# A change to a kernel

A Trainium2 kernel in Tile. Each change is traced through the code before it is run; then its result is given, and at the end why.

## The inputs

From the reference program:

~~~python
D_MODEL = 1024
BATCH = 1
SEQ = 512
DEPTH = 1
CTX_LEN = 256
GRID_W = 64
CHUNK = 64
EPS = 1e-6
GLA_HEADS = 4
GLA_DK = 64
GLA_DV = 128
GLA_INNER = GLA_HEADS * GLA_DV
GLA_RANK = 16
GLA_GATE_NORM = 16.0
SSD_HEADS = 8
SSD_P = 64
SSD_N = 64
SSD_GROUPS = 2
SSD_INNER = SSD_HEADS * SSD_P
SSD_CONV_DIM = SSD_INNER + 2 * SSD_GROUPS * SSD_N
CONV_K = 3
D_MIX = GLA_INNER + SSD_INNER
D_FF = -(-8 * D_MODEL // (3 * 256)) * 256
PROJ_SIZES = (GLA_HEADS * GLA_DK, GLA_HEADS * GLA_DK, GLA_INNER, GLA_INNER, 2 * GLA_RANK,
              SSD_INNER, SSD_CONV_DIM, 2 * SSD_HEADS)
D_IN_PROJ = sum(PROJ_SIZES)
PROJ_SPLITS = tuple(int(s) for s in np.cumsum(PROJ_SIZES)[:-1])
DEPTH_2 = 2
N_BRANCH = 4
BRANCH_WIDTH = 256
HEAD_DIM = 64
N_HEADS = BRANCH_WIDTH // HEAD_DIM
MLA_Q_RANK = 256
MLA_KV_RANK = 128
MLA_NOPE_DIM = 64
MLA_ROPE_DIM = 32
MLA_V_DIM = BRANCH_WIDTH // N_HEADS
ROPE_BASE = 10000.0
CONV_CH = BRANCH_WIDTH
CONV_WIDTH = 31
FORGET_BIAS_INIT = 3.0
TOP_K = 2
def setup_inputs(seed=0):
    out = dict(first_inputs(seed))
    for name, value in second_inputs(seed + 1).items():
        if name != "x":
            out[name + "_2"] = value
    return out
def setup_inputs(seed=0):
    import zlib
    import numpy as np
    out = dict(_drawn_inputs(seed))
    spreads = {}
    factors = {'conv_b': 4.02,
     'gla_bg_f': 2.769,
     'gla_bg_b': 2.969,
     'b_gate_2': 8.0,
     'b_forget_2': 56.232,
     'mla_q_norm_2': 8.0,
     'mla_kv_norm_2': 8.0,
     'conv_b_2': 6.546,
     'conv_ln_g_2': 7.291,
     'conv_ln_b_2': 8.0,
     'b_router_group_2': 4.623,
     'b_router_expert_2': 6.121}
    for name, (base, spread) in spreads.items():
        noise = np.random.default_rng([zlib.crc32(name.encode()), seed]).standard_normal(out[name].shape)
        drawn = base * np.exp(spread * noise) if base else spread * noise
        out[name] = jnp.asarray(drawn.astype(out[name].dtype))
    for name, factor in factors.items():
        out[name] = (out[name] * factor).astype(out[name].dtype)
    return out
~~~

## The kernel

This version passes the check below. Parts that the changes do not touch are left out, as marked.

~~~python
from contextlib import ExitStack
import numpy as np
import concourse.bass as bass
import concourse.tile as tile
from concourse import mybir
F32 = mybir.dt.float32
F32R = mybir.dt.float32r
BF = mybir.dt.bfloat16
I32 = mybir.dt.int32
AF = mybir.ActivationFunctionType
OP = mybir.AluOpType
AX = mybir.AxisListType.X
PSUM = bass.MemoryType.PSUM
DRAM = bass.MemoryType.DRAM
D = 1024
T = 512
TC = 256
TA = T + TC
NEG = -1.0e30
FF = 2816
# ... lines 21 to 26 stand in the diff
        self.parts = []
        self.n = 0
    def add(self, name, a):
        a = np.ascontiguousarray(a)
        self.at[name] = self.n
        self.parts.append(a)
        self.n += a.shape[-1]
def per_part(v):
    return np.asarray(v).reshape(-1, 128).T
def kpack(w):
    k, n = w.shape
    return w.reshape(k // 128, 128, n).transpose(1, 0, 2)
def flat(parts):
    return np.concatenate([np.ascontiguousarray(p).reshape(-1) for p in parts])
def pack(i):
    i = {k: np.asarray(v) for k, v in i.items()}
    a = {}
    a["x"] = i["x"].reshape(T, D)
    a["ctx"] = i["ctx"].reshape(TC, D)
    a["cT"] = np.ascontiguousarray(np.stack([per_part(i["c"][0]), per_part(i["c_ctx"])], axis=2))
    w = kpack(i["w_mod"][0]).reshape(128, 8, 24, 256).transpose(2, 0, 1, 3)
    a["wmod"] = np.ascontiguousarray(w).reshape(24, 128, 2048)
    wi = kpack(i["w_in"][0])
    q, k, v, r, lr, z, xbc, dt = np.split(wi, np.cumsum([256, 256, 512, 512, 32, 512, 768])[:7], axis=2)
    lrdt = np.concatenate([lr, dt], axis=2)
    units = [xbc[:, :, 0:256], xbc[:, :, 256:512], xbc[:, :, 512:768], lrdt, k, v[:, :, :256], v[:, :, 256:], q,
             r[:, :, :256], r[:, :, 256:], z[:, :, :256], z[:, :, 256:]]
    a["win"] = flat(units)
    wg = np.zeros((32, 512), np.float32)
    wg[0:16, 0:256] = i["gla_wg_f"][0]
    wg[16:32, 256:512] = i["gla_wg_b"][0]
    a["wg"] = wg
# ... lines 59 to 61 left out
    a["wff"] = flat([np.concatenate([wgt[:, :, 128 * f:128 * f + 128], wup[:, :, 128 * f:128 * f + 128]], axis=2)
                     for f in range(NFT)])
    wd = kpack(i["w_down"][0])
    a["wdn"] = flat([wd[:, 11 * s + k0:11 * s + k1, 512 * h:512 * h + 512]
                     for s in range(2) for h in range(2) for k0, k1 in ((0, 4), (4, 8), (8, 11))])
    C0, C1, C2 = consts()
    V = C1
# ... lines 69 to 71 left out
    cw = i["conv_w"][0].reshape(9, 768)
    V.add("convw", np.concatenate([per_part(cw[t]) for t in range(9)], axis=1))
# ... lines 74 to 78 left out
    V = C2
    for l in range(2):
# ... lines 81 to 84 left out
        units = [cq]
# ... lines 86 to 102 left out
        ge = np.concatenate([g("w_exp_gate").reshape(32, 8, 128, 256), g("w_exp_up").reshape(32, 8, 128, 256)], axis=3)
        a[f"weg{l}"] = np.ascontiguousarray(ge.transpose(0, 2, 1, 3)).reshape(32, 128, 4096)
        de = g("w_exp_down").reshape(32, 2, 128, 1024)
        a[f"wed{l}"] = np.ascontiguousarray(de.reshape(32, 2, 128, 2, 512).transpose(0, 2, 3, 1, 4)).reshape(32, 128, 2048)
        V.add(f"bgate{l}", per_part(g("b_gate")))
        V.add(f"cw{l}", np.concatenate([per_part(g("conv_w")[t]) for t in range(31)], axis=1))
# ... lines 109 to 115 left out
    a["pos"] = i["positions_2"].reshape(T)
    for n, c in enumerate((C0, C1, C2)):
        a[f"cst{n}"] = np.ascontiguousarray(np.concatenate(c.parts, axis=1))
    R = Cols()
# ... lines 120 to 125 left out
    for l in range(2):
        for n in ("ln1_g", "ln1_b", "ln2_g", "ln2_b"):
            R.add(f"{n}{l}", i[n + "_2"][l])
        R.add(f"br{l}", np.concatenate([i["b_router_group_2"][l], i["b_router_expert_2"][l]]))
    a["rows"] = np.concatenate(R.parts)
    return a, (C0, C1, C2), R
def consts():
    p = np.arange(128)
    r, c = p[:, None], p[None, :]
    f = np.float32
    C0, C1, C2 = Cols(), Cols(), Cols()
    C0.add("ident", (r == c).astype(f))
    C0.add("ones", np.ones((128, 128), f))
    C0.add("mnb", np.where(r >= c, 0, NEG).astype(f))
    C1.add("trif", (r <= c).astype(f))
    C1.add("trib", (r >= c).astype(f))
    C1.add("mnf", np.where(r <= c, 0, NEG).astype(f))
    C1.add("mgl", ((r < c) + 2.0 * (r == c)).astype(f))
    s = np.zeros((128, 2), f)
    for g in range(4):
        s[32 * g, 0] = 1
        s[32 * g + 1, 1] = 1
    C1.add("sel", s)
    C1.add("selb", np.repeat(s[:, :1], 128, axis=1))
# ... lines 150 to 156 stand in the diff
    C2.add("sgn", np.where(p % 32 < 16, -1.0, 1.0).reshape(128, 1).astype(f))
    return C0, C1, C2
class K:
    def __init__(self, tc, aps, out, C, R, dbg=None):
        self.tc, self.nc, self.i, self.out = tc, tc.nc, aps, out
        self.R, self.C, self.dbg = R, C, dbg
        self.ct = {}
        self.es = ExitStack()
        self.cst = self.es.enter_context(tc.tile_pool(name="cst", bufs=1))
        self.wraw = self.es.enter_context(tc.tile_pool(name="wraw", bufs=3))
        self.wsp = self.es.enter_context(tc.tile_pool(name="wsp", bufs=6))
        self.small = self.es.enter_context(tc.tile_pool(name="small", bufs=3))
        self.consts(0, self.cst)
    def dump(self, name, ap):
        if self.dbg is not None and name in self.dbg:
            self.nc.gpsimd.dma_start(self.dbg[name], ap)
    def flat_ap(self, name, off, p, n):
        t = self.i[name]
        return bass.AP(tensor=t.tensor, offset=t.offset + off, ap=[[n, p], [1, n]])
    def load(self, name, off, n):
        R = self.wraw.tile([128, 2048], F32, name="R")
        self.nc.sync.dma_start(R[:, :n], self.flat_ap(name, off, 128, n))
        return R
    def row(self, name, off, n, p=128):
        t = self.i["rows"]
        return bass.AP(tensor=t.tensor, offset=t.offset + self.R.at[name] + off, ap=[[0, p], [1, n]])
    def consts(self, n, pool):
        t = pool.tile([128, self.C[n].n], F32, name=f"ct{n}")
        self.nc.gpsimd.dma_start(t, self.i[f"cst{n}"])
        for name, a in self.C[n].at.items():
# ... lines 187 to 190 left out
    def con(self, name, n=128):
        return self.vec(name, 0, n)
    def split(self, ap, n, lo=None):
        nc = self.nc
        H = self.wsp.tile([128, 512], F32R, name="H")
        L = self.wsp.tile([128, 512], F32R, name="L")
        nc.scalar.copy(H[:, :n], ap)
        (lo or nc.vector).tensor_sub(L[:, :n], ap, H[:, :n])
        return H, L
    def mm3(self, out, aH, aL, bH, bL, first, last):
        mm = self.nc.tensor.matmul
        mm(out, aH, bH, start=first, stop=False)
        mm(out, aH, bL, start=False, stop=False)
        mm(out, aL, bH, start=False, stop=last)
    def halves(self, R, kt, w, lo=None):
# ... lines 206 to 208 left out
        for k0 in range(0, kt, hk):
            k1 = min(kt, k0 + hk)
            H, L = self.split(R[:, k0 * w:k1 * w], (k1 - k0) * w, lo and lo[k0 // hk])
# ... lines 212 to 216 left out
    def o1_s(self, ks, kt, cts, toks, alloc, evac):
        for ci, (c0, m) in enumerate(cts):
            ps = alloc(ci)
            for k in range(kt):
                H, L = ks[k]
# ... lines 222 to 227 left out
    def o2a_s(self, ks, kt, tts, alloc, evac, c0, n):
        for (xH, xL), t, to in tts:
            ps = alloc(to)
            s = slice(t * 128, t * 128 + 128)
            for k in range(kt):
                H, L = ks[k]
                self.mm3(ps[:, :n], xH[:, k, s], xL[:, k, s], H[:, c0:c0 + n], L[:, c0:c0 + n], k == 0, k == kt - 1)
            evac(to, ps)
    def o2b(self, name, off, kts, xH, xL, kbase, alloc, evac):
        ps = [alloc(tt) for tt in range(4)]
        nk = sum(kts)
        k = 0
        for n in kts:
            R = self.load(name, off, n * 512)
# ... lines 242 to 254 left out
        for _ in range(3):
# ... lines 256 to 258 left out
class Mod:
    def __init__(self, k, pool, bank):
        self.k, self.mp, self.bank = k, pool, bank
    def unit(self, u):
        k, nc = self.k, self.k.nc
        R = k.load("wmod", u * 128 * 2048, 2048)
        p = self.bank()
        Rv = R.rearrange("p (k w) -> p k w", w=256)
        for kt in range(8):
# ... lines 268 to 283 left out
    def scale(self, c0, gain, name):
# ... lines 285 to 301 left out
def block1_start(k):
    tc, nc = k.tc, k.nc
    V, A, G = nc.vector, nc.scalar, nc.gpsimd
    i = k.i
    xtp = k.xtp
    hH = xtp.tile([128, 8, T], F32R, name="xH")
    hL = xtp.tile([128, 8, T], F32R, name="xL")
    cH = xtp.tile([128, 8, TC], F32R, name="cH")
    cL = xtp.tile([128, 8, TC], F32R, name="cL")
    with ExitStack() as es:
        P = lambda name, bufs, **kw: es.enter_context(tc.tile_pool(name=name, bufs=bufs, reuse_waits="tile", **kw))
        pp = P("pp", 2, space=PSUM)
        ps = P("ps", 4, space=PSUM)
        mp, m1 = P("mod", 2), P("mod1", 1)
# ... lines 316 to 337 left out
        for kt in range(8):
            p = pp.tile([128, TA], F32, name="bk2")
            for t in range(6):
                nc.tensor.transpose(p[:, t * 128:t * 128 + 128], xin[:, t, kt * 128:kt * 128 + 128], k.con("ident"))
# ... lines 342 to 349 left out
def block1_mixer(k, hl, hc):
    tc, nc = k.tc, k.nc
    V, A, G = nc.vector, nc.scalar, nc.gpsimd
    mm = nc.tensor.matmul
    i = k.i
    ident = k.con("ident")
    with ExitStack() as es:
        P = lambda name, bufs, **kw: es.enter_context(tc.tile_pool(name=name, bufs=bufs, reuse_waits="tile", **kw))
# ... lines 358 to 361 left out
        def nxt(n):
            nonlocal off
            R = k.load("win", off, 8 * n)
# ... lines 365 to 384 left out
        with ExitStack() as e2:
            P2 = lambda name, bufs, **kw: e2.enter_context(tc.tile_pool(name=name, bufs=bufs, reuse_waits="tile", **kw))
            pp = P2("pp", 2, space=PSUM)
            ps = P2("ps", 4, space=PSUM)
# ... lines 389 to 391 left out
            ep = P2("ep", 1)
            wg = ep.tile([32, 512], F32, name="wg")
# ... lines 394 to 397 left out
            def conv_ev(ft, p):
# ... lines 399 to 409 left out
                E = V
                w = lambda t: k.vec("convw", 6 * t + ft)
                for t in range(9):
                    src = xp[:, t // 3:t // 3 + 8, t % 3:t % 3 + 64]
# ... lines 414 to 417 left out
                if ctxp:
                    for t in range(3):
                        src = xc[:, t:t + 256]
# ... lines 421 to 517 left out
            rt = k.xtp.tile([128, 4, 512], F32, name="rt", tag="cH")
# ... lines 519 to 524 left out
        ps = P("ps", 1, space=PSUM)
# ... lines 526 to 598 left out
        pv = rb()
# ... lines 600 to 605 left out
        with tc.If(rv > 0):
            with tc.For_i(0, 128, 1) as it:
# ... lines 608 to 618 left out
                for ft in range(2):
                    for c in range(4):
# ... lines 621 to 630 left out
                        t1 = two.tile([128, 2], F32, name="gt1")
# ... lines 632 to 659 left out
        for c in range(4):
            cur, nx = (c + 1) % 2, c % 2
            cs = slice(c * 128, c * 128 + 128)
            py = ps.tile([128, 512], F32, name="py")
# ... lines 664 to 678 left out
            for g in range(2):
                E = []
# ... lines 681 to 727 left out
        oH = k.xtp.tile([128, 8, T], F32R, name="xH")
        oL = k.xtp.tile([128, 8, T], F32R, name="xL")
        for kt in range(8):
            p = rb()
            src = rt if kt < 4 else zt
            c0 = 128 * (kt % 4)
# ... lines 734 to 739 left out
def block1_tail(k, oH, oL):
    tc, nc = k.tc, k.nc
    V, A, G = nc.vector, nc.scalar, nc.gpsimd
    i = k.i
    xr = k.xr = k.es.enter_context(tc.tile_pool(name="xrp", bufs=1, side="right", reuse_waits="tile")).tile([128, 4, D], F32, name="xr")
    with ExitStack() as es:
        P = lambda name, bufs, **kw: es.enter_context(tc.tile_pool(name=name, bufs=bufs, reuse_waits="tile", **kw))
        ps = P("ps", 8, space=PSUM)
        one, two = P("one", 1), P("two", 2)
        bank = lambda *_: ps.tile([128, 512], F32, name="bk")
        ident = k.con("ident")
# ... lines 751 to 757 left out
        def evac(half, first=True, last=True):
# ... lines 759 to 793 left out
        fH = k.xtp.tile([128, 8, T], F32R, name="xH")
        fL = k.xtp.tile([128, 8, T], F32R, name="xL")
        xa = k.xtp.tile([128, 2, D], F32, name="xa", tag="cH")
        xb = k.xtp.tile([128, 2, D], F32, name="xb", tag="cL")
# ... lines 798 to 800 left out
        for kt in range(8):
# ... lines 802 to 809 left out
        for s in range(2):
            uH = one.tile([128, 11, T], F32R, name="uH")
            uL = one.tile([128, 11, T], F32R, name="uL")
            for f in range(11):
                R = k.load("wff", (11 * s + f) * 128 * 2048, 2048)
                got = {}
                def ev(ci, p, f=f, got=got):
# ... lines 817 to 820 left out
                    else:
                        h = two.tile([128, T], F32, name="hh")
                        V.tensor_tensor(h, got["g"], p, op=OP.mult)
                        A.copy(uH[:, f], h)
# ... lines 825 to 828 left out
        M5 = one.tile([128, D], F32, name="M5", tag="M")
        md.rowvec([20, 21, 22, 23], "nffnp", M5)
        residual(M5)
        k.dump("xb1", xr)
class LN:
    def __init__(self, k, g, b):
        self.k, self.g, self.b = k, g, b
        self.st = {}
    def half(self, t, h):
        k = self.k
        if t not in self.st:
            self.st[t] = k.small.tile([128, 2, 6], F32, name="bst", bufs=4)
        k.nc.vector.bn_stats(self.st[t][:, h], k.xr[:, t, 512 * h:512 * h + 512])
    def finish(self, t):
        k, nc = self.k, self.k.nc
        V, A, G = nc.vector, nc.scalar, nc.gpsimd
        small = lambda name, n=1: k.small.tile([128, n], F32, name=name, bufs=4)
        mv, v, r, n = small("bmv", 2), small("lnv"), small("lnr"), small("lnn")
        V.bn_aggr(mv, self.st.pop(t))
        V.tensor_scalar(v, mv[:, 1:2], 1e-5, None, op0=OP.add)
        k.rsqrt(r, v, 1)
        V.scalar_tensor_tensor(n, mv[:, 0:1], -1.0, r, op0=OP.mult, op1=OP.mult)
        for h in range(2):
            x = k.xr[:, t, 512 * h:512 * h + 512]
            A.activation(x, x, AF.Identity, bias=n, scale=r)
            V.tensor_mul(x, x, self.g[h])
            G.tensor_add(x, x, self.b[h])
def rope_tables(k):
    nc = k.nc
    V, A, G = nc.vector, nc.scalar, nc.gpsimd
# ... lines 859 to 864 stand in the diff
        a = p.tile([128, T], F32, name="ra")
        n = p.tile([128, T], F32, name="rn")
        V.tensor_copy(a, pi)
        V.tensor_scalar(a, a, k.con("invf", 1), None, op0=OP.mult)
        V.tensor_scalar(n, a, float(1.0 / (2 * np.pi)), 12582912.0, op0=OP.mult, op1=OP.add)
        V.tensor_scalar(n, n, 12582912.0, None, op0=OP.subtract)
        rem = 2 * np.pi
        for bits in (8, 8, 8, 24):
            e = np.floor(np.log2(rem)) + 1 - bits
            c = np.floor(rem / 2.0 ** e) * 2.0 ** e if bits < 24 else float(np.float32(rem))
            V.scalar_tensor_tensor(a, n, -float(c), a, op0=OP.mult, op1=OP.add)
            rem -= c
# ... lines 877 to 879 left out
        V.tensor_scalar(sin, sin, k.con("sgn", 1), None, op0=OP.mult)
        V.tensor_scalar(a, a, float(np.pi / 2), None, op0=OP.add)
        V.tensor_scalar(n, a, float(np.pi), None, op0=OP.is_gt)
        V.scalar_tensor_tensor(a, n, -float(2 * np.pi), a, op0=OP.mult, op1=OP.add)
# ... lines 884 to 886 left out
def transposed_split(k, bank, xH, xL):
    nc = k.nc
    for t in range(4):
        for h in range(2):
            p = bank()
            for c in range(4):
                nc.tensor.transpose(p[:, 128 * c:128 * c + 128], k.xr[:, t, 512 * h + 128 * c:512 * h + 128 * c + 128],
                                    k.con("ident"))
            pv = p.rearrange("p (c t) -> p c t", c=4)
            o = slice(4 * h, 4 * h + 4), slice(128 * t, 128 * t + 128)
            nc.scalar.copy(xH[:, o[0], o[1]], pv)
            nc.vector.tensor_sub(xL[:, o[0], o[1]], pv, xH[:, o[0], o[1]])
def layer_mix(k, l):
    tc, nc = k.tc, k.nc
    V, A, G = nc.vector, nc.scalar, nc.gpsimd
    mm = nc.tensor.matmul
    i, xr = k.i, k.xr
    ident = k.con("ident")
    with ExitStack() as es:
        P = lambda name, bufs, **kw: es.enter_context(tc.tile_pool(name=name, bufs=bufs, reuse_waits="tile", **kw))
        es_a = ExitStack()
        pa = P("pa", 1, space=PSUM)
        bank = lambda *_: pa.tile([128, 512], F32, name="bk", bufs=3)
        pbank = lambda *_: pa.tile([128, 512], F32, name="pj")
        abank = lambda *_: pa.tile([128, 512], F32, name="sc", bufs=2)
# ... lines 912 to 916 left out
        xtp, s1 = P("xt2", 1, side="right"), P("s1", 1)
        xH = xtp.tile([128, 8, T], F32R, name="xH")
        xL = xtp.tile([128, 8, T], F32R, name="xL")
# ... lines 920 to 927 left out
        def nxt(n):
            nonlocal off
            R = k.load(f"win{l}", off, 8 * n)
# ... lines 931 to 934 left out
        hb = s1.tile([128, 32], F32, name="hb")
        V.tensor_scalar(hb, k.vec(f"bgate{l}", 0, 32), 0.5, None, op0=OP.mult)
        cw = s1.tile([128, 62], F32, name="cw")
# ... lines 938 to 946 left out
        pA = es_a.enter_context(tc.tile_pool(name="pA", bufs=1, reuse_waits="tile"))
# ... lines 948 to 970 left out
        def conv(n):
            while taps and n:
                n -= 1
                f, t = taps.pop(0)
                src, w = hp[:, f, t:t + 512], cw[:, 2 * t + f:2 * t + f + 1]
# ... lines 976 to 979 left out
        R = nxt(196)
# ... lines 981 to 1012 left out
        A.activation(fa[fr], krf[fr], AF.Abs, bias=bfc)
        A.activation(fa[fr], fa[fr], AF.Exp, scale=-1.0)
        A.activation(fa[fr], fa[fr], AF.Ln, bias=1.0)
        V.tensor_scalar(fm[fr], krf[fr], bfc, 0.0, op0=OP.add, op1=OP.min)
        V.tensor_sub(fa[fr], fa[fr], fm[fr])
        G.memset(one[fr], 1.0)
        V.tensor_tensor_scan(fx[fr], one[fr], fa[fr], 0.0, op0=OP.mult, op1=OP.add)
        V.tensor_copy(fx[0:4], fx[fr])
        R = k.load(f"mla{l}", 0, 1536)
        conv(8)
        qt, kt = k.big([4, 512]), k.big([4, 512])
# ... lines 1024 to 1064 left out
        pv = pbank()
# ... lines 1066 to 1084 left out
        def gates(n):
# ... lines 1086 to 1093 left out
            for d in range(4):
                R = k.load(f"wgt{l}", (4 * b + d) * 128 * 2048, 2048)
                k.o1(R, 8, 256, cts, lat, bank, gev(d))
            return tg
        def branch(n, tg, yH, yL):
# ... lines 1099 to 1108 left out
            for h in range(2):
                R = k.load(f"wbr{l}", (2 * b + h) * 128 * 1024, 1024)
                k.o1(R, 2, 512, [(128 * c, 128) for c in range(4)], [((yH, yL), 0, T, 0)], pbank, pev(4 * h))
        def attend(kind, q, kk, v, scale, yH, yL, osc):
            for pr_ in range(2):
                for qt in range(4):
# ... lines 1115 to 1117 left out
                    mx = k.small.tile([128, 2], F32, name="amx")
# ... lines 1119 to 1159 left out
                    A.activation(yH[:, pr_, qs], o[:, 0:128], AF.Copy, scale=osc)
                    V.scalar_tensor_tensor(yL[:, pr_, qs], o[:, 0:128], osc, yH[:, pr_, qs], op0=OP.mult, op1=OP.subtract)
        aH, aL = yst()
        attend("mla", qh, kh, mv, 96.0 ** -0.5, aH, aL, 1.0)
        k.dump(f"ya{l}", aH.bitcast(F32))
        branch(2, gates(2), ysH, ysL)
        fxq = qkv(k.big([4, 256]))
# ... lines 1167 to 1172 left out
        k.dump(f"yd{l}", dH.bitcast(F32))
        branch(1, gates(1), bH, bL)
        branch(3, gates(3), dH, dL)
        mH = xtp.tile([128, 8, T], F32R, name="mH", tag="xH")
        mL = xtp.tile([128, 8, T], F32R, name="mL", tag="xL")
        for kt in range(8):
            m = (mb if kt > 3 else ma)[:, kt % 4]
            A.copy(mH[:, kt], m)
# ... lines 1181 to 1185 left out
        ln = LN(k, lg, lb)
        def oev(c):
            def f(t, p):
                m = tgt()
                A.activation(m[:, :256], p[:, :256], AF.Copy, scale=0.5)
                s = xr[:, t, 256 * c:256 * c + 256]
                V.scalar_tensor_tensor(s, s, ALPHA, m[:, :256], op0=OP.mult, op1=OP.add)
                if c % 2:
                    ln.half(t, c // 2)
                if c == 3:
                    ln.finish(t)
            return f
        for c in range(4):
            R = k.load(f"wo{l}", c * 128 * 2048, 2048)
            k.o2a(R, 8, 256, [((mH, mL), t, t) for t in range(4)], bank, oev(c))
        k.dump(f"xm{l}", xr)
def layer_moe(k, l):
    tc, nc = k.tc, k.nc
    V, A, G = nc.vector, nc.scalar, nc.gpsimd
# ... lines 1205 to 1247 stand in the diff
            V.scalar_tensor_tensor(oh, oh, -100.0, it[:, None, 0:n].to_broadcast([128, 4, n]), op0=OP.mult, op1=OP.add)
            mi = rt([4], "mi")
# ... lines 1250 to 1366 stand in the diff
            hH = ep.tile([128, 2, 128], F32R, name="hH")
            hL = ep.tile([128, 2, 128], F32R, name="hL")
# ... lines 1369 to 1433 stand in the diff
                nc.sync.dma_start(k.out[128 * t:128 * t + 128], xr[:, t])
        k.dump(f"xo{l}", xr)
def body(tc, aps, out, C, R, dbg=None):
    k = K(tc, aps, out, C, R, dbg)
# ... lines 1438 to 1444 stand in the diff
                k.consts(1, k.c1p)
                hl, hc = block1_start(k)
                oH, oL = block1_mixer(k, hl, hc)
                block1_tail(k, oH, oL)
        else:
            k.xr = k.es.enter_context(tc.tile_pool(name="xrp", bufs=1, side="right", reuse_waits="tile")).tile([128, 4, D], F32, name="xr")
            nc.sync.dma_start(k.xr, aps["x1"].rearrange("(t p) d -> p t d", p=128))
        k.c2 = k.es.enter_context(tc.tile_pool(name="c2", bufs=1, reuse_waits="tile"))
        k.consts(2, k.c2)
        rope_tables(k)
        bp = k.es.enter_context(tc.tile_pool(name="big", bufs=8, reuse_waits="tile"))
        k.big = lambda shape, dt=F32: bp.tile([128] + shape, dt, name="B", tag="B")
        for l in range(2):
            layer_mix(k, l)
            layer_moe(k, l)
def kernel(**inputs):
    import concourse.bacc as bacc
    from concourse.bass_utils import run_bass_kernel_spmd
    arrays, C, R = pack(inputs)
    nc = bacc.Bacc("TRN2", target_bir_lowering=False, num_devices=1)
    aps, dram = {}, {}
    for name, a in arrays.items():
        dram[f"in_{name}_dram"] = a
        aps[name] = nc.dram_tensor(f"in_{name}_dram", a.shape, mybir.dt.from_np(a.dtype), kind="ExternalInput").ap()
    out = nc.dram_tensor("out_0_dram", (T, D), F32, kind="ExternalOutput").ap()
# ... lines 1470 to 1472 left out
    return r.results[0]["out_0_dram"].reshape(1, T, D)
~~~

## The check

Each version is built for the chip and then run in the instruction-level simulator with its race detector on. The run must end, and the outputs must be finite and agree with the reference within bounds. A version can fail by a data race, a semaphore race, a deadlock, NaN or inf, wrong values, a read of memory that it has not written, or a refusal by the build. The simulator fills memory that was never written with NaN and refuses most reads of bytes that still belong to an earlier tile. Tile gives a tile its slot at its first write; tiles of one tag take their slots in the order in which the code first writes them, while other ready work may be reordered; a deadlock over slots is found when the kernel is built. The race detector takes semaphore waits and drains, with what follows from them, as order. Queue order serves between TensorE's matmuls and transposes, except in the row-tile case below; on another engine it does not order a compute instruction's write after an earlier compute instruction's read, whatever the distance. It also counts as data races, when nothing orders them, two engines on one PSUM bank and 32-partition quadrant, reads included; two matmuls from different row tiles of one tiling mode into one bank and quadrant; and two Pool instructions in which different Q7 cores both read or both write the same 16 partitions, the cores being counted from each operand's start partition. A wait on an engine's compute instruction covers its earlier compute instructions. Most reads of SBUF or PSUM bytes last written under another tensor's name are refused, padding included.

## Change 1, to the kernel above

~~~diff
--- before.py
+++ after.py
@@ -21,6 +21,7 @@
 NFT = FF // 128
 ORDER = (2, 0, 1, 3)
 ALPHA = 4.0 ** 0.25
+NS = 30
 class Cols:
     def __init__(self):
         self.at = {}
@@ -150,7 +151,7 @@
     C1.add("hm", np.stack([(p < 64), (p >= 64)], axis=1).astype(f))
     C2.add("strict", np.where(r > c, 0, NEG).astype(f))
     C2.add("stri", (r < c).astype(f))
-    C2.add("iota", np.broadcast_to(c, (128, 128)).astype(f))
+    C2.add("iota", np.broadcast_to(np.arange(256), (128, 256)).astype(f))
     C2.add("pid", r.astype(f))
     inv = f(10000.0) ** (-np.arange(16, dtype=f) / f(16))
     C2.add("invf", inv[p % 16].reshape(128, 1).astype(f))
@@ -859,6 +860,12 @@
     cos = k.c2.tile([128, T], F32, name="cos")
     sin = k.c2.tile([128, T], F32, name="sin")
     with k.tc.tile_pool(name="rope", bufs=1, reuse_waits="tile") as p:
+        zero = p.tile([128, 512], F32, name="zero")
+        G.memset(zero, 0.0)
+        for yd in k.yd:
+            for n in range(2):
+                G.dma_start(yd[T * n:T * n + T].rearrange("(p a) (b d) -> p (a b) d", p=128, d=512),
+                            zero[:, None, :].to_broadcast([128, 8, 512]))
         pi = p.tile([128, T], I32, name="pi")
         t = k.i["pos"]
         G.dma_start(pi, bass.AP(tensor=t.tensor, offset=t.offset, ap=[[0, 128], [1, T]]))
@@ -1205,43 +1212,52 @@
     mm = nc.tensor.matmul
     i, xr = k.i, k.xr
     ident = k.con("ident")
-    xd, yd = k.xd[l], k.yd[l]
+    yd = k.yd[l]
+    units = 0
+    def raw(src):
+        nonlocal units
+        n = units % 11
+        units += 1
+        R = k.big([2048]) if n < 8 else k.wraw.tile([128, 2048], F32, name="R")
+        nc.sync.dma_start(R, src)
+        return R
     with ExitStack() as es:
         P = lambda name, bufs, **kw: es.enter_context(tc.tile_pool(name=name, bufs=bufs, reuse_waits="tile", **kw))
-        mr = P("mraw", 2)
-        ep = P("ep", 2)
         s1 = P("m1", 1)
         pp = P("mps", 1, space=PSUM)
         gb = lambda: pp.tile([128, 512], F32, name="gb", bufs=2)
         db = lambda: pp.tile([128, 512], F32, name="db", bufs=2)
         xb = lambda: pp.tile([128, 512], F32, name="xb", bufs=3)
         hb = lambda: pp.tile([128, 512], F32, name="hb")
-        wr = s1.tile([128, 8, 36], F32, name="wr")
+        XS = s1.tile([128, 8, 2 * T], F32, name="XS")
+        wr = k.wsp.tile([128, 512], F32, name="wr", tag="L")[:, :288].rearrange("p (k n) -> p k n", n=36)
         nc.scalar.dma_start(wr, i[f"wr{l}"])
         br = s1.tile([128, 36], F32, name="br")
         nc.scalar.dma_start(br, k.row(f"br{l}", 0, 36))
         L = s1.tile([128, 4, 36], F32, name="L")
+        ex = ExitStack()
+        px = ex.enter_context(tc.tile_pool(name="mx", bufs=1, reuse_waits="tile"))
+        xH = px.tile([128, 4, D], F32R, name="xH")
+        xL = px.tile([128, 4, D], F32R, name="xL")
         for t in range(4):
-            nc.scalar.dma_start(xd[128 * t:128 * t + 128], xr[:, t])
-            xT = ep.tile([128, 8, 128], F32, name="xT", tag="xT", bufs=1)
             pl = gb()
             for h in range(2):
                 p = xb()
                 for c in range(4):
                     nc.tensor.transpose(p[:, 128 * c:128 * c + 128], xr[:, t, 512 * h + 128 * c:512 * h + 128 * c + 128], ident)
-                (A.copy if h else V.tensor_copy)(xT[:, 4 * h:4 * h + 4], p.rearrange("p (c t) -> p c t", c=4))
-            for kt in range(8):
-                mm(pl[:36, 0:128], wr[:, kt], xT[:, kt], start=kt == 0, stop=kt == 7)
-            lT = ep.tile([128, 128], F32, name="lT", bufs=1)
-            A.copy(lT[:36], pl[:36, 0:128])
-            p = hb()
-            nc.tensor.transpose(p[:, 0:36], lT[:36], ident[:36, :36])
-            V.tensor_add(L[:, t], p[:, 0:36], br)
-        for t in range(4):
-            G.tensor_scalar(xr[:, t], xr[:, t], ALPHA, None, op0=OP.mult)
+                xT = k.wsp.tile([128, 4, 128], F32, name="xT", tag="L")
+                (A.copy if h else V.tensor_copy)(xT, p.rearrange("p (c t) -> p c t", c=4))
+                for c in range(4):
+                    kt = 4 * h + c
+                    mm(pl[:, :36], xT[:, c], wr[:, kt], start=kt == 0, stop=kt == 7)
+            V.tensor_add(L[:, t], pl[:, :36], br)
+            for h in range(2):
+                s = slice(512 * h, 512 * h + 512)
+                A.copy(xH[:, t, s], xr[:, t, s])
+                (V if t == 3 and h else G).tensor_sub(xL[:, t, s], xr[:, t, s], xH[:, t, s])
         rt = lambda shape, name: s1.tile([128] + shape, F32, name=name)
         k.dump(f"L{l}", L)
-        it = k.con("iota")
+        it = k.con("iota", 256)
         def first(vals, n, oh, mx):
             V.reduce_max(mx, vals, axis=AX)
             V.tensor_tensor(oh, vals, mx[:, :, None].to_broadcast([128, 4, n]), op=OP.is_ge)
@@ -1250,117 +1266,146 @@
             V.tensor_reduce(mi, oh, axis=AX, op=OP.min)
             V.tensor_tensor(oh, oh, mi[:, :, None].to_broadcast([128, 4, n]), op=OP.is_equal)
         bc = lambda a, n: a[:, :, None].to_broadcast([128, 4, n])
-        tid, tid2 = rt([4], "tid"), rt([4], "tid2")
-        G.tensor_scalar(tid, it[:, 0:4], 128.0, k.con("pid", 1), op0=OP.mult, op1=OP.add)
-        G.tensor_scalar(tid, tid, 1.0, None, op0=OP.add)
-        G.tensor_scalar(tid2, tid, 512.0, None, op0=OP.add)
         og, gm = rt([4, 4], "og"), rt([4], "gm")
         first(L[:, :, 0:4], 4, og, gm)
-        pe = rt([4, 4, 8], "pe")
-        V.tensor_tensor(pe, L[:, :, 4:36].rearrange("p t (g e) -> p t g e", e=8),
-                        og[:, :, :, None].to_broadcast([128, 4, 4, 8]), op=OP.mult)
-        se = rt([4, 8], "se")
-        V.reduce_sum(se, pe.rearrange("p t g e -> p t e g"), axis=AX)
-        oh = [rt([4, 8], "oh0"), rt([4, 8], "oh1")]
+        gn = rt([4, 4], "gn")
+        V.tensor_scalar(gn, og, -NEG, NEG, op0=OP.mult, op1=OP.add)
+        tmp = k.wsp.tile([128, 4, 4, 32], F32, name="tmp", tag="L")
+        se, Mb = tmp[:, 2], tmp[:, 3]
+        V.tensor_tensor(se.rearrange("p t (g e) -> p t g e", e=8), L[:, :, 4:36].rearrange("p t (g e) -> p t g e", e=8),
+                        gn[:, :, :, None].to_broadcast([128, 4, 4, 8]), op=OP.add)
         m1, m2 = rt([4], "m1"), rt([4], "m2")
         M = [rt([4, 32], "M0"), rt([4, 32], "M1")]
+        first(se, 32, M[0], m1)
+        V.scalar_tensor_tensor(se, M[0], 2 * NEG, se, op0=OP.mult, op1=OP.add)
+        first(se, 32, M[1], m2)
+        V.tensor_add(Mb, M[0], M[1])
+        p = gb()
+        mm(p[:, 0:128], k.con("stri"), Mb.rearrange("p t e -> p (t e)"), start=True, stop=False)
+        for t in range(3):
+            mm(p[:, 32 * t + 32:128], k.con("ones"), Mb[:, t:t + 1].to_broadcast([128, 3 - t, 32]), start=False, stop=t == 2)
+        for t in range(4):
+            mm(p[:, 128:160], k.con("ones"), Mb[:, t], start=t == 0, stop=t == 3)
+        cnt, st, sw = rt([32], "cnt"), rt([32], "st"), rt([32], "sw")
+        wi = s1.tile([128, 32], I32, name="wi")
+        V.tensor_copy(cnt, p[:, 128:160])
+        V.tensor_tensor_scan(st, k.con("ones", 32), cnt, 0.0, op0=OP.mult, op1=OP.add)
+        V.tensor_sub(st, st, cnt)
+        rk, sj, pos, wx = ([rt([4], f"{n}{j}") for j in range(2)] for n in ("rk", "sj", "ps", "wx"))
+        tm = [tmp[:, 0], tmp[:, 1]]
+        stb = st[:, None, :].to_broadcast([128, 4, 32])
+        pv = p[:, 0:128].rearrange("p (t e) -> p t e", e=32)
+        for j in range(2):
+            V.tensor_tensor(tm[j], pv, M[j], op=OP.mult)
+            V.reduce_sum(rk[j], tm[j], axis=AX)
+            V.tensor_tensor(tm[j], stb, M[j], op=OP.mult)
+            V.reduce_sum(sj[j], tm[j], axis=AX)
+            V.tensor_add(pos[j], rk[j], sj[j])
+        for c in range(4):
+            S = [k.wsp.tile([128, 2, 256], F32R, name="S", tag="H") for _ in range(2)]
+            for t in range(4):
+                s = S[t // 2][:, t % 2]
+                V.tensor_scalar(s, it, pos[0][:, t:t + 1], None, op0=OP.is_equal)
+                V.scalar_tensor_tensor(s, it, pos[1][:, t:t + 1], s, op0=OP.is_equal, op1=OP.add)
+            if c < 3:
+                for j in range(2):
+                    V.tensor_scalar(pos[j], pos[j], -256.0, None, op0=OP.add)
+            for d2 in range(4):
+                p = xb()
+                for d in range(2):
+                    ds = slice(256 * d2 + 128 * d, 256 * d2 + 128 * d + 128)
+                    for t in range(4):
+                        mm(p[:, 256 * d:256 * d + 256], xH[:, t, ds], S[t // 2][:, t % 2], start=t == 0, stop=False)
+                    for t in range(4):
+                        mm(p[:, 256 * d:256 * d + 256], xL[:, t, ds], S[t // 2][:, t % 2], start=False, stop=t == 3)
+                (A.copy if d2 % 2 else V.tensor_copy)(XS[:, 2 * d2:2 * d2 + 2, 256 * c:256 * c + 256],
+                                                      p.rearrange("p (a n) -> p a n", a=2))
+        for j in range(2):
+            V.tensor_add(pos[j], rk[j], sj[j])
+        ex.close()
+        ep = P("ep", 2)
+        def window():
+            V.tensor_scalar(sw, st, 2.0 * T - 128, None, op0=OP.min)
+            V.tensor_copy(wi, sw)
+        window()
+        wsj = rt([4], "wsj")
+        bad = rt([4], "bad")
+        def places():
+            for j in range(2):
+                V.tensor_scalar(wsj, sj[j], 2.0 * T - 128, None, op0=OP.min)
+                V.tensor_sub(wx[j], pos[j], wsj)
+                V.tensor_scalar(bad, rk[j], 0.0, None, op0=OP.is_lt)
+                V.scalar_tensor_tensor(bad, rk[j], 128.0, bad, op0=OP.is_ge, op1=OP.add)
+                V.scalar_tensor_tensor(wx[j], bad, 1000.0, wx[j], op0=OP.mult, op1=OP.add)
+        tid = rt([4], "tid")
+        V.tensor_scalar(tid, it[:, 0:4], 128.0, k.con("pid", 1), op0=OP.mult, op1=OP.add)
+        V.tensor_scalar(tid, tid, 1.0, None, op0=OP.add)
+        V.tensor_sub(m2, m2, m1)
+        A.activation(m2, m2, AF.Exp)
+        V.tensor_tensor(gn, L[:, :, 0:4], bc(gm, 4), op=OP.subtract)
+        A.activation(gn, gn, AF.Exp)
+        gp = rt([4], "gp")
+        V.reduce_sum(gp, gn, axis=AX)
+        V.tensor_scalar(m1, m2, 1.0, None, op0=OP.add)
+        V.tensor_mul(m1, m1, gp)
+        wk = rt([4], "wk")
+        V.reciprocal(wk, m1)
         rhs = [rt([4, 2, 32], "rhs0"), rt([4, 2, 32], "rhs1")]
         for j in range(2):
-            first(se, 8, oh[j], m2 if j else m1)
+            V.tensor_tensor(rhs[j][:, :, 0], M[j], bc(tid, 32), op=OP.mult)
+            V.tensor_tensor(rhs[j][:, :, 1], M[j], bc(wk, 32), op=OP.mult)
             if j == 0:
-                V.scalar_tensor_tensor(se, oh[0], NEG, se, op0=OP.mult, op1=OP.add)
-            V.tensor_tensor(M[j].rearrange("p t (g e) -> p t g e", e=8), og[:, :, :, None].to_broadcast([128, 4, 4, 8]),
-                            oh[j][:, :, None, :].to_broadcast([128, 4, 4, 8]), op=OP.mult)
-            G.tensor_tensor(rhs[j][:, :, 0], M[j], bc(tid, 32), op=OP.mult)
-            G.tensor_tensor(rhs[j][:, :, 1], M[j], bc(tid2 if j else tid, 32), op=OP.mult)
-        Cx = rt([5, 32], "Cx")
-        Mb = rt([4, 32], "Mb")
-        V.tensor_add(Mb, M[0], M[1])
-        V.memset(Cx[:, 0], 0.0)
-        for t in range(4):
-            V.tensor_add(Cx[:, t + 1], Cx[:, t], Mb[:, t])
-        p = gb()
-        mm(p[:, 0:128], k.con("stri"), Mb.rearrange("p t e -> p (t e)"), start=True, stop=False)
-        mm(p[:, 0:128], k.con("ones"), Cx[:, 0:4].rearrange("p t e -> p (t e)"), start=False, stop=True)
-        mm(p[:, 128:160], k.con("ones"), Cx[:, 4], start=True, stop=True)
-        rk = [rt([4], "rk0"), rt([4], "rk1")]
-        for j in range(2):
-            tm = rt([4, 32], "rtm")
-            V.tensor_tensor(tm, p[:, 0:128].rearrange("p (t e) -> p t e", e=32), M[j], op=OP.mult)
-            V.reduce_sum(rk[j], tm, axis=AX)
-        ws = rt([32], "ws")
-        wk = [rt([4], "w0"), rt([4], "w1")]
-        wv = [rt([4, 32], "wv0"), rt([4, 32], "wv1")]
-        ix = [s1.tile([128, 32], I32, name=f"ix{j}") for j in range(2)]
-        def weights():
-            V.tensor_sub(m2, m2, m1)
-            A.activation(m2, m2, AF.Exp)
-            ge, gp = rt([4, 4], "ge"), rt([4], "gp")
-            V.tensor_tensor(ge, L[:, :, 0:4], bc(gm, 4), op=OP.subtract)
-            A.activation(ge, ge, AF.Exp)
-            V.reduce_sum(gp, ge, axis=AX)
-            V.tensor_scalar(m1, m2, 1.0, None, op0=OP.add)
-            V.tensor_mul(m1, m1, gp)
-            V.reciprocal(wk[0], m1)
-            V.tensor_mul(wk[1], wk[0], m2)
-            for j in range(2):
-                V.tensor_tensor(wv[j], M[j], bc(wk[j], 32), op=OP.mult)
-        def tables(w=None):
-            p, q = gb(), hb()
-            Rs = {}
-            Ra = ep.tile([128, 8, 128], F32, name="Ra", tag="xT", bufs=1)
-            for j in range(2):
-                for t in range(4):
-                    R = Rs[j, t] = Ra[:, 4 * j + t]
-                    V.tensor_scalar(R, it, rk[j][:, t:t + 1], None, op0=OP.is_equal)
-            for n, (a, R) in enumerate(Rs.items()):
-                mm(p[:, :64], R, rhs[a[0]][:, a[1]].rearrange("p a e -> p (a e)"), start=n == 0, stop=n == 7)
-            for j in range(2):
-                z = ep.tile([128, 32], F32, name="z")
-                V.tensor_scalar(z, p[:, 32 * j:32 * j + 32], 0.0, 99999.0, op0=OP.is_equal, op1=OP.mult)
-                V.scalar_tensor_tensor(ix[j], p[:, 32 * j:32 * j + 32], -1.0, z, op0=OP.add, op1=OP.add)
-            if w:
-                w()
-            for n, (a, R) in enumerate(Rs.items()):
-                mm(q[:, :32], R, wv[a[0]][:, a[1]], start=n == 0, stop=n == 7)
-            V.tensor_copy(ws, q[:, :32])
-        tables(weights)
+                V.tensor_scalar(tid, tid, float(T), None, op0=OP.add)
+                V.tensor_mul(wk, wk, m2)
+        ix = s1.tile([128, 32], I32, name="ix")
+        tk = [rt([32], "tk0"), rt([32], "tk1")]
+        ws, z = rt([32], "ws"), rt([32], "z")
+        def tables():
+            places()
+            q = hb()
+            for n in range(8):
+                j, t = n // 4, n % 4
+                R = k.wsp.tile([128, 128], F32, name="Rt", tag="L")
+                V.tensor_scalar(R, it[:, 0:128], wx[j][:, t:t + 1], None, op0=OP.is_equal)
+                mm(q[:, :64], R, rhs[j][:, t].rearrange("p a e -> p (a e)"), start=n == 0, stop=n == 7)
+            V.tensor_copy(ws, q[:, 32:64])
+            V.tensor_scalar(z, q[:, 0:32], 0.0, 99999.0, op0=OP.is_equal, op1=OP.mult)
+            V.scalar_tensor_tensor(tk[0], q[:, 0:32], -1.0, z, op0=OP.add, op1=OP.add)
+            V.tensor_copy(ix, tk[0])
+            V.tensor_scalar(z, tk[0], float(T), -float(T), op0=OP.is_ge, op1=OP.mult)
+            V.tensor_add(tk[0], tk[0], z)
+            V.tensor_scalar(tk[1], tk[0], -256.0, None, op0=OP.add)
+        tables()
         k.dump(f"ws{l}", ws)
         mc = rt([4], "mc")
-        V.reduce_max(mc[:, 0:1], p[:, 128:160], axis=AX)
+        V.reduce_max(mc[:, 0:1], cnt, axis=AX)
         for n in (1, 2, 3):
             V.tensor_scalar(mc[:, n:n + 1], mc[:, 0:1], 128.0 * n, None, op0=OP.is_gt)
         nx = s1.tile([128, 1], I32, name="nx")
         V.reduce_sum(mc[:, 0:1], mc[:, 1:4], axis=AX)
         V.tensor_copy(nx, mc[:, 0:1])
-        xe = [s1.tile([128, D], F32, name=f"xe{j}") for j in range(2)]
-        for t in xe:
-            G.memset(t, 0.0)
-        def up(n, wg, i0):
-            x = xe[n % 2]
-            G.indirect_dma_start(out=x, out_offset=None, in_=xd, in_offset=bass.IndirectOffsetOnAxis(ap=i0, axis=0),
-                                 bounds_check=T - 1, oob_is_err=False)
+        def at(ap):
+            E = mybir.EngineType
+            v = nc.values_load(ap, engines=(E.Activation, E.DVE, E.Pool), min_val=0, max_val=2 * T - 128,
+                               skip_runtime_bounds_check_because="bounded by the minimum taken above")
+            return bass.ds(v, 128)
+        def up(wg, w):
             eH = ep.tile([128, 8, 128], F32R, name="eH")
             eL = ep.tile([128, 8, 128], F32R, name="eL")
             for h in range(2):
-                p = xb()
-                for c in range(4):
-                    kt = 4 * h + c
-                    nc.tensor.transpose(p[:, 128 * c:128 * c + 128], x[:, 128 * kt:128 * kt + 128], ident)
-                pv = p.rearrange("p (c t) -> p c t", c=4)
-                A.copy(eH[:, 4 * h:4 * h + 4], pv)
-                V.tensor_sub(eL[:, 4 * h:4 * h + 4], pv, eH[:, 4 * h:4 * h + 4])
+                s = slice(4 * h, 4 * h + 4)
+                A.copy(eH[:, s], XS[:, s, w])
+                (G if h else V).tensor_sub(eL[:, s], XS[:, s, w], eH[:, s])
             pgu = gb()
             for u in range(2):
                 for j, (H, L) in enumerate(k.halves(wg[u], 4, 512, (V, V, G, V) if u else (V, G, V, V))):
                     kt = 4 * u + j
                     k.mm3(pgu, eH[:, kt], eL[:, kt], H, L, kt == 0, kt == 7)
             s = ep.tile([128, 256], F32, name="es")
-            h = ep.tile([128, 256], F32, name="eh")
             A.activation(s, pgu[:, 0:256], AF.Silu)
-            V.tensor_tensor(h, s, pgu[:, 256:512], op=OP.mult)
-            return h
-        def down(h, wd, i1, w):
+            V.tensor_tensor(s, s, pgu[:, 256:512], op=OP.mult)
+            return s
+        def down(h, wd):
             p = hb()
             for c in range(2):
                 nc.tensor.transpose(p[:, 128 * c:128 * c + 128], h[:, 128 * c:128 * c + 128], ident)
@@ -1369,65 +1414,92 @@
             pv = p[:, :256].rearrange("p (c t) -> p c t", c=2)
             A.copy(hH, pv)
             V.tensor_sub(hL, pv, hH)
-            y = ep.tile([128, D], F32, name="ey")
             pd = [db(), db()]
             for n, (H, L) in enumerate(k.halves(wd, 4, 512, (V, G, V, V))):
                 c = n % 2
                 k.mm3(pd[n // 2], hH[:, c], hL[:, c], H, L, c == 0, c == 1)
+            return pd
+        def scatter(pd, e):
+            y = ep.tile([128, D], F32, name="ey")
+            w = ws[:, e:e + 1]
             A.activation(y[:, :512], pd[0], AF.Copy, scale=w)
             V.tensor_scalar(y[:, 512:], pd[1], w, None, op0=OP.mult)
-            G.indirect_dma_start(out=yd, out_offset=bass.IndirectOffsetOnAxis(ap=i1, axis=0), in_=y, in_offset=None,
-                                 bounds_check=2 * T - 1, oob_is_err=False)
-        units = 0
-        def raw(src):
-            nonlocal units
-            n = units % 13
-            units += 1
-            if n < 8:
-                R = k.big([2048])
+            G.indirect_dma_start(out=yd, out_offset=bass.IndirectOffsetOnAxis(ap=ix[:, e:e + 1], axis=0), in_=y,
+                                 in_offset=None, bounds_check=2 * T - 1, oob_is_err=False)
+        def keep(pd, w, t0, t1):
+            y = k.big([2, 2, 512], F32R)
+            for h in range(2):
+                A.activation(y[:, 0, h], pd[h], AF.Copy, scale=w)
+                V.scalar_tensor_tensor(y[:, 1, h], pd[h], w, y[:, 0, h], op0=OP.mult, op1=OP.subtract)
+            ST = ep.tile([128, 512], F32R, name="ST", tag="ey")
+            V.tensor_scalar(ST[:, 0:256], it, t0, None, op0=OP.is_equal)
+            V.tensor_scalar(ST[:, 256:512], it, t1, None, op0=OP.is_equal)
+            return ST, y
+        def combine(kept, done=None):
+            for t in range(4):
+                for h in range(2):
+                    p = xb()
+                    n = 2 * len(kept)
+                    for a, (ST, y) in enumerate(kept):
+                        for b in range(2):
+                            mm(p, ST[:, 128 * t:128 * t + 128], y[:, b, h], start=a + b == 0, stop=2 * a + b == n - 1)
+                    x = xr[:, t, 512 * h:512 * h + 512]
+                    V.tensor_add(x, x, p)
+                    if done:
+                        done(t, h)
+        weg, wed = i[f"weg{l}"], i[f"wed{l}"]
+        kept = []
+        def finish(e, h, wd):
+            pd = down(h, wd)
+            if e < NS:
+                scatter(pd, e)
             else:
-                R = (k.wraw if n < 11 else mr).tile([128, 2048], F32, name="R")
-            nc.sync.dma_start(R, src)
-            return R
-        weg, wed = i[f"weg{l}"], i[f"wed{l}"]
+                kept.append(keep(pd, ws[:, e:e + 1], tk[0][:, e:e + 1], tk[1][:, e:e + 1]))
+            if e == NS - 1:
+                for t in range(4):
+                    ya = k.big([2, D])
+                    for j in range(2):
+                        G.dma_start(ya[:, j], yd[T * j + 128 * t:T * j + 128 * t + 128])
+                    x = xr[:, t]
+                    V.scalar_tensor_tensor(x, x, ALPHA, ya[:, 0], op0=OP.mult, op1=OP.add)
+                    V.tensor_add(x, x, ya[:, 1])
         later = None
         for e in range(32):
-            if e == 29:
+            if e == 30:
                 lgb = k.big([2, D])
                 nc.scalar.dma_start(lgb[:, 0], k.row(f"ln2_g{l}", 0, D))
                 nc.scalar.dma_start(lgb[:, 1], k.row(f"ln2_b{l}", 0, D))
             wg = [raw(weg[e][:, 2048 * u:2048 * u + 2048]) for u in range(2)]
             wd = raw(wed[e])
-            h = up(e, wg, ix[0][:, e:e + 1])
+            h = up(wg, at(wi[0:1, e:e + 1]) if e else slice(0, 128))
             if later:
-                down(*later)
-            later = h, wd, ix[1][:, e:e + 1], ws[:, e:e + 1]
-        down(*later)
+                finish(*later)
+            later = e, h, wd
+        finish(*later)
+        combine(kept)
         rv = nc.values_load(nx[0:1, 0:1], min_val=0, max_val=3)
         with tc.If(rv > 0):
             with tc.For_i(0, rv, 1):
                 for j in range(2):
                     V.tensor_scalar(rk[j], rk[j], -128.0, None, op0=OP.add)
+                    V.tensor_scalar(sj[j], sj[j], 128.0, None, op0=OP.add)
+                V.tensor_scalar(st, st, 128.0, None, op0=OP.add)
+                window()
                 tables()
                 with tc.For_i(0, 32, 1) as ev:
                     de = bass.ds(ev, 1)
-                    c0 = s1.tile([128, 2], I32, name="c0")
-                    c1 = s1.tile([128, 1], F32, name="c1")
-                    for j in range(2):
-                        V.tensor_copy(c0[:, j:j + 1], ix[j][:, de])
-                    V.tensor_copy(c1, ws[:, de])
+                    c0 = s1.tile([128, 1], I32, name="c0")
+                    cw = s1.tile([128, 3], F32, name="cw")
+                    V.tensor_copy(c0, wi[:, de])
+                    for n, a in enumerate((ws, tk[0], tk[1])):
+                        V.tensor_copy(cw[:, n:n + 1], a[:, de])
                     wg = [raw(weg[de, :, 2048 * u:2048 * u + 2048].rearrange("o p n -> (o p) n")) for u in range(2)]
                     wd = raw(wed[de].rearrange("o p n -> (o p) n"))
-                    down(up(0, wg, c0[:, 0:1]), wd, c0[:, 1:2], c1)
+                    pd = down(up(wg, at(c0[0:1, 0:1])), wd)
+                    combine([keep(pd, cw[:, 0:1], cw[:, 1:2], cw[:, 2:3])])
         ln = LN(k, [lgb[:, 0, :512], lgb[:, 0, 512:]], [lgb[:, 1, :512], lgb[:, 1, 512:]])
         for t in range(4):
-            ya = k.big([2, D])
-            for j in range(2):
-                (nc.scalar if j else nc.sync).dma_start(ya[:, j], yd[T * j + 128 * t:T * j + 128 * t + 128])
-            for h, c0, c1, E in ((0, 0, 512, V), (1, 512, 1024, G)):
-                x = xr[:, t, c0:c1]
-                V.tensor_add(x, x, ya[:, 0, c0:c1])
-                E.tensor_add(x, x, ya[:, 1, c0:c1])
+            for h in range(2):
                 ln.half(t, h)
             ln.finish(t)
             if l == 1:
@@ -1438,7 +1510,6 @@
     nc = k.nc
     with k.es:
         dp = k.es.enter_context(tc.tile_pool(name="dp", bufs=1, space=DRAM))
-        k.xd = [dp.tile([T, D], F32, name=f"xd{l}") for l in range(2)]
         k.yd = [dp.tile([2 * T, D], F32, name=f"yd{l}") for l in range(2)]
         if aps.get("x1") is None:
             with tc.tile_pool(name="xtp", bufs=1) as k.xtp, tc.tile_pool(name="c1", bufs=1) as k.c1p:
~~~

### Trace

1. Hunks in order.
- `NS = 30`; `iota` grows to 256 columns.
- `rope_tables`: tile `zero`, four GpSimd DMAs zero both `yd`.
- `layer_moe` head: `xd`, `mraw` dropped; `raw` cycles 11 units (8 `big`, 3 `wraw`); `XS` [128,8,1024] in `m1`; `wr`, `xT` on `wsp` tag "L"; pool `mx` with `xH`, `xL`; logits computed directly in `gb`.
- Routing: `tmp` on tag "L", rank/count matmuls in one `gb` bank, scan, `S` on tag "H", gather matmuls into `xb`, `ep` opened after `ex.close()`, `tables` on `hb`, `at`, `up` with register slices.
- `down` returns `pd`; new `scatter`, `keep` (tag "B", `ST` on tag "ey"), `combine`; `ya` loads move into expert 29's `finish`; `lgb` at e == 30.
- `body`: `xd` removed.

2. Zeroing DMA. Destination `(p a) (b d) -> p (a b) d` on 512×1024: a = 4, b = 2, shape [128,8,512], each element named once. The source repeats with step 0; the Trainium skill, "DMA: Bandwidth & Descriptors", allows a repeating source and forbids only a repeating destination. `G.memset(zero)` is the first write. The DMA and later scatters use the same `yd` tile, so Tile orders them.

3. Tag "L" (6 slots). `wr` lives through the routing loop; `xT` is allocated 8 times, each released after four matmuls. `tmp` is 512 fp32, the tag's size. `tmp` quarters: 2 written by the `se` add, 3 by `Mb`, 0 and 1 by `tm[j]` before `reduce_sum`. Its last read precedes `tables`. `Rt` tiles die after one matmul. At most about three live; no cycle.

4. Router accumulation. `pl[:, :36]`, start at kt 0, stop at kt 7; the interleaved transposes go to `xb`, other banks. `xT[:, c]` is [d, token], `wr[:, kt]` [d, 36]: output [token, 36]. PSUM: gb 2 + db 2 + xb 3 + hb 1 = 8 banks.

5. Selection. `gn` is 0 for the chosen group, −1e30 elsewhere. `first` with n = 32: `oh*-100 + iota` gives minimum idx−100, unique. Masking adds −2e30, finite. Second pick lies in the chosen group. `L` is shadowed only inside `up`.

6. Rank bank. Does a second `start=True` spoil the first group? `stri` writes columns 0:128 with start; t = 0,1,2 add into 32:128, 64:128, 96:128, widths 96, 64, 32 matching `[3-t, 32]`. The count group starts afterwards at 128:160. The Trainium skill, "PSUM — Partial Sum Buffer", says the start flag clears bits, not data, and the first group has ended. Readers `cnt` and `pv` are all VectorE with one PSUM input. The same holds for the two d groups in each gather bank: sequential, each opened by its own start, one reader engine per tile.

7. Positions. `st` = exclusive prefix of `cnt`, total 1024; `pos = rk + sj` is a permutation of 0..1023. c = 0 matches 0..255; after three shifts of −256, c = 3 matches 768..1023. `pos` is restored after the loop. `XS[:, 2*d2:2*d2+2, 256c:256c+256]` over d2, c = 0..3 covers all of `XS`. `S` takes 2 of 6 "H" slots per trip.

8. Windows. `sw = min(st, 896)`; window w..w+127 ≤ 1023, in bounds. `wx = pos − min(sj,896)`: unclamped it equals `rk`; clamped it is at most 1023−896 = 127. Expert 0 has st = 0, matching `slice(0,128)`. Overflow pass: `rk−128`, `sj+128`, `st+128` keep `wx` consistent; `bad` pushes finished tokens past 127 (pos − wsj ≥ −128·3, plus 1000). Two tokens of different experts can share a row of `q`, but `rhs` separates them by expert column. Rows of other experts get weight 0 and index −1+99999 = 99998, skipped by `bounds_check`.

9. Indices. j = 0: tid−1 = token; j = 1: token+512. `tk[0]` subtracts 512 when ≥ 512; 99998 becomes 99486, matching no iota value. `ST[:, 0:256]` covers tokens 0..255, `ST[:, 256:512]` 256..511. `q` (hb) is read only by VectorE.

10. Residual. ALPHA is applied once in `finish` at e = 29: `x*ALPHA + ya0 + ya1`; `yd` rows of experts 30, 31 and of overflow tokens are the zeros of step 2, then `combine` adds them. The router and `xH/xL` read `xr` earlier. Each layer has its own `yd`. Values close.

11. Tag "B" (8 slots), last trips. Unit n = units % 11, three per expert. e = 29: 87, 88, 89 → n 10, 0, 1 (wraw, B, B). e = 30: `lgb` (B), 90–92 → n 2, 3, 4 (B). Then `finish(29)`: four `ya`. e = 31: 93–95 → n 5, 6, 7 (B); `finish(30)`: y30; `finish(31)`: y31. Order of first writes: wd29, lgb, 90, 91, 92, ya0–3, 93, 94, 95, y30, y31. At ya0: live lgb, 92, possibly 90, 91, wd29; each `ya` frees after two VectorE ops. 93–95 wait behind ya3, which waits on scatter 29, which of the tiles listed needs only wd29. At y30: lgb, 92, 93, 94, 95, y30 = 6. At y31: lgb, 95, y30, y31. Inside the `If`: units 96–98 → n 8, 9, 10, all three `wraw` slots, plus one y and `lgb`. Whether `layer_mix` holds a "B" tile across is not fully shown; the passing version also cycled 8. No cycle.

12. Tag "ey" (2 slots). Scatter `y` tiles free after their DMA; ST30 and ST31 take both until `combine`; no third request comes before it. `db`: pd30 is read by `keep` before `down(31)` needs the two slots. In `keep`, `pd[h]` is read by ScalarE then VectorE; the second reads `y[:,0,h]`, a true dependency. In `combine` the group starts at a+b = 0 and stops at 3 (or 1).

13. Register slices. `wi` is written by `window()` before the 31 `values_load`s and rewritten in the loop behind the `If` boundary. GpSimd reads `XS`, `eH` in SBUF only, same partitions. 31 loads on three engines could strain registers if hoisted; the Trainium skill does not say how many exist. `c0` is rewritten per inner trip across a back-edge barrier. The passing code's fp32r writers include GpSimd `tensor_sub` through `lo`, and `is_equal` into F32R holds 0/1 exactly.

14. Space, KiB per partition. Persistent: wraw 24, wsp 24, big 64, xr 16, cos/sin 4, ct0 1.5, ct2 about 2.5 (part of it left out), small about 1: roughly 137. `m1`: XS 32, plus L 0.6, M 1, rhs 2, about ten [32] tiles 1.3, small tiles about 1: about 38. With `mx` 32: about 207. With `ep` after `mx` closes: eH 8, eL 8, es 2, hH/hL 4, ey 8 = 30: about 205. The Trainium skill, "SBUF — State Buffer", gives about 208 usable. The margin is near 1 KiB, but `small` tags and C2 entries sit in omitted lines, so the byte total cannot be formed. The printed lines do not show an overflow; `wr`, `xT`, `tmp`, `S`, `Rt` borrow existing slots and `mraw` (16) is gone.

15. Weighing. No fault is certain from the printed lines. The open risks are a build refusal on space (step 14) or registers (step 13). The riskiest new access is the read of `yd` rows that no scatter writes, closed by the zeroing `G.dma_start(yd[T*n:T*n+T]...)`; next, `XS[:, s, w]`, bounded by `min(st, 896)`. The forecast is a pass, with a build refusal as the likeliest alternative.

Verdict before the run: it passes the check (chance of passing: 60 in 100).

### Result

The version passed the check.

## Why change 1 passed

A near version deadlocked:

~~~text
DeadlockException: Deadlock detected!
Tile H_15320 (needed by I-15222, BassTileConditionalBlock from kernel.py::1480) is waiting for a slot of tag 'H' (without tag= or offset=, a tile's tag is its name) of pool 'wsp' (bufs=6); only 2 of that tag's slots are held (by ST_15160, ST_15205), but this control-flow block can't start until as many are free as its body uses.
If the tiles on a line above must be live at the same time, raise bufs= for their tag or give some of them another tag.
  line 1541, in kernel: with tile.TileContext(nc, schedule_with_timeline_sim=True) as tc:
~~~

From that version to this one:

~~~diff
--- before.py
+++ after.py
@@ -1432,5 +1432,5 @@
                 A.activation(y[:, 0, h], pd[h], AF.Copy, scale=w)
                 V.scalar_tensor_tensor(y[:, 1, h], pd[h], w, y[:, 0, h], op0=OP.mult, op1=OP.subtract)
-            ST = k.wsp.tile([128, 512], F32R, name="ST", tag="H")
+            ST = ep.tile([128, 512], F32R, name="ST", tag="ey")
             V.tensor_scalar(ST[:, 0:256], it, t0, None, op0=OP.is_equal)
             V.tensor_scalar(ST[:, 256:512], it, t1, None, op0=OP.is_equal)
@@ -1477,4 +1477,5 @@
             later = e, h, wd
         finish(*later)
+        combine(kept)
         rv = nc.values_load(nx[0:1, 0:1], min_val=0, max_val=3)
         with tc.If(rv > 0):
@@ -1498,11 +1499,10 @@
                     combine([keep(pd, cw[:, 0:1], cw[:, 1:2], cw[:, 2:3])])
         ln = LN(k, [lgb[:, 0, :512], lgb[:, 0, 512:]], [lgb[:, 1, :512], lgb[:, 1, 512:]])
-        def done(t, h):
-            ln.half(t, h)
-            if h:
-                ln.finish(t)
-                if l == 1:
-                    nc.sync.dma_start(k.out[128 * t:128 * t + 128], xr[:, t])
-        combine(kept, done)
+        for t in range(4):
+            for h in range(2):
+                ln.half(t, h)
+            ln.finish(t)
+            if l == 1:
+                nc.sync.dma_start(k.out[128 * t:128 * t + 128], xr[:, t])
         k.dump(f"xo{l}", xr)
 def body(tc, aps, out, C, R, dbg=None):
~~~

The tight place is the entry to `tc.If(rv > 0)`. The deciding rule comes from the near version's message, not from a skill page: a control-flow block "can't start until as many are free as its body uses".

There, `keep` took `ST` from tag "H" of `wsp` (6 slots). The tiles `ST_15160` and `ST_15205`, likely those of experts 30 and 31, had their last reader in `combine(kept, done)`, placed after the `If`. That left 6 − 2 = 4 slots. By the message this is too few for the body, which draws "H" through `k.halves` and `keep`. The block waited for slots that only code behind it could release.

Here `combine(kept)` stands before `rv = nc.values_load(...)`. Both `ST` and both kept `y` tiles have their last read before the block, and of these tags only `lgb` crosses it, one of 8 "B" slots.

`ST` now sits on tag "ey" (2 slots), and both are held until `combine(kept)`. Moving the tag alone would likely shift the deadlock to "ey", since the body's `keep` asks for one; moving `combine` alone might have sufficed (neither run). The simulator pass settles nothing about the chip.

The trace in hindsight. Step 12 came closest: "ST30 and ST31 take both until `combine`". It never says that `combine(kept)` precedes the `If`. Step 11 assumes that release silently, and no step counts "H" at block entry.

False steps:
- Step 5, "`L` is shadowed only inside `up`": `down` also binds `(H, L)`. This is harmless.
- Step 14, "ct2 about 2.5": the printed entries already give 128+128+256+3+2×(32+62) = 703 columns, 2.75 KiB.

Step 3 leaves out the "L" tiles of `split`. Steps 11 and 14 rested on left-out lines, and step 13 left the register count open. The pass settles the space and register doubts for the build.

To carry over. When a change keeps tiles alive for a reader later in the code, check whether a `tc.If` lies between the write and the last read. If so, count per tag whether `bufs` minus the held tiles that the block's body does not itself use still covers the tiles that the body uses, or `bufs` if it uses more, as with "H" here.
